# A change to a kernel

A Trainium2 kernel in Tile. Each change is traced through the code before it is run; then its result is given, and at the end why.

## The inputs

From the reference program:

~~~python
D_MODEL = 1024
BATCH = 1
SEQ = 512
DEPTH = 2
D_MIX = D_MODEL
CONV_W = D_MIX // 4
CONV_K = 31
POOL_W = D_MIX // 4
POOL_WINDOWS = (2, 4, 8, 16)
POOL_G = 4
POOL_GW = POOL_W // POOL_G
HEAD_DIM = 64
ATTN_W = D_MIX // 2
N_HEADS = ATTN_W // HEAD_DIM
IDX_HEADS = 4
IDX_DIM = 64
TOPK_MAX = 256
Q_BLOCK = 128
ROPE_THETA = 10000.0
PLE_DIM = 256
EPS = 1e-6
SPLITS = (CONV_W, CONV_W, CONV_W,
          POOL_W, POOL_W,
          ATTN_W, ATTN_W, ATTN_W, ATTN_W,
          IDX_HEADS * IDX_DIM, IDX_DIM, IDX_HEADS)
D_IN = 3 * CONV_W + 2 * POOL_W + 4 * ATTN_W + IDX_HEADS * IDX_DIM + IDX_DIM + IDX_HEADS
N_META = 16
H_A = 4
QK_NOPE = 128
QK_ROPE = 64
V_DIM = 128
Q_LORA = 256
KV_LORA = 128
H_B = 8
N_B = 64
RW = H_B * N_B
DECAY_LORA = 64
AAA_LORA = 64
GATE_LORA = 128
VRES_LORA = 32
RWKV_GN_EPS = 64e-5
MIX = H_A * V_DIM + RW
MLA_COLS = Q_LORA + KV_LORA + QK_ROPE
RWKV_COLS = 3 * RW + 2 * DECAY_LORA + 2 * AAA_LORA + GATE_LORA
IN_COLS = MLA_COLS + RWKV_COLS
def setup_inputs(seed=0):
    out = dict(first_inputs(seed))
    for name, value in second_inputs(seed + 1).items():
        if name != "x":
            out[name + "_2"] = value
    return out
def setup_inputs(seed=0):
    import zlib
    import numpy as np
    out = dict(_drawn_inputs(seed))
    spreads = {}
    factors = {'conv_dw_b': 4.052,
     'conv_ln_b': 8.0,
     'conv_pw_b': 4.11,
     'pool_b': 4.48,
     'mla_q_norm_2': 8.0,
     'mla_kv_norm_2': 4.697,
     'mla_out_norm_2': 6.317,
     'rwkv_w2_2': 4.129,
     'rwkv_k_k_2': 8.0,
     'rwkv_k_a_2': 4.715,
     'rwkv_gn_g_2': 8.0,
     'rwkv_gn_b_2': 8.0,
     'rwkv_v0_2': 3.174,
     'rwkv_v1_2': 2.749,
     'rwkv_v2_2': 2.78,
     'moe_b_group_2': 8.0,
     'moe_b_expert_2': 8.0}
    for name, (base, spread) in spreads.items():
        noise = np.random.default_rng([zlib.crc32(name.encode()), seed]).standard_normal(out[name].shape)
        drawn = base * np.exp(spread * noise) if base else spread * noise
        out[name] = __import__('jax').numpy.asarray(drawn.astype(out[name].dtype))
    for name, factor in factors.items():
        out[name] = (out[name] * factor).astype(out[name].dtype)
    return out
~~~

## The kernel

This version passes the check below. Parts that the changes do not touch are left out, as marked.

~~~python
import math
from contextlib import ExitStack
import numpy as np
import concourse.bass as bass
import concourse.tile as tile
from concourse import mybir
F32 = mybir.dt.float32
F32R = mybir.dt.float32r
I32 = mybir.dt.int32
AF = mybir.ActivationFunctionType
ALU = mybir.AluOpType
AX = mybir.AxisListType
PSUM = bass.MemoryType.PSUM
DRAM = bass.MemoryType.DRAM
D = 1024
S = 512
NM = 16
L2 = 528
HALF = 264
# ... lines 20 to 47 left out
TT = [(0, 16), (16, 128), (144, 128), (272, 128), (400, 128)]
# ... lines 49 to 51 left out
    for t, (t0, n) in enumerate(TT):
# ... lines 53 to 57 left out
def shape_constants2():
# ... lines 59 to 63 left out
    c["ident"] = np.eye(128, dtype=np.float32)
# ... lines 65 to 78 left out
        same = (i[:, None] // (2 * m)) == (i[None, :] // (2 * m))
# ... lines 80 to 84 left out
    for j in range(8):
        c[f"row{j}"] = ((r[:, None] // 8 == r[None, :] // 8) & (r[:, None] % 8 == j)).astype(np.float32)
# ... lines 87 to 116 left out
    P1[_k] = _o
    _o += _n
N_P1 = _o
def cols(v):
    return np.ascontiguousarray(v.reshape(-1, 128).T)
# ... lines 122 to 128 stand in the diff
def pack_p2(x, l):
    p = np.zeros((128, N_P2), np.float32)
    def put(k, v):
        c = cols(np.asarray(v).reshape(-1))
        p[:, P2[k]:P2[k] + c.shape[1]] = c
    for k, n in (("mup", "rwkv_mu_prev"), ("mun", "rwkv_mu_next"), ("w0", "rwkv_w0"), ("a0", "rwkv_a0"), ("k_k", "rwkv_k_k"),
# ... lines 135 to 140 stand in the diff
def pack_p1(x, l):
    b = x["b_in"][l]
    p = np.zeros((128, N_P1), np.float32)
    p[:, P1["b_in"]:P1["b_in"] + 28] = cols(b[:3584])
    p[:68, P1["b_ki"]] = b[3584:3652]
# ... lines 146 to 151 left out
class K:
    def __init__(self, tc, A, es):
        self.tc, self.nc, self.A = tc, tc.nc, A
        self.dr = es.enter_context(tc.tile_pool(name="dr", bufs=1, space=DRAM))
        self.g2 = None
        self.sb = None
        self.n = 0
    def pool(self, es, name, nps=6, nps2=1):
        self.sb = es.enter_context(self.tc.tile_pool(name=name, bufs=1))
        self.pp = es.enter_context(self.tc.tile_pool(name="p" + name, bufs=8, space=PSUM))
        self.nps, self.nps2 = nps, nps2
    def t(self, tag, shape, bufs, dt=F32):
        self.n += 1
        return self.sb.tile(list(shape), dt, tag=tag, name=f"{tag}_{self.n}", bufs=bufs)
    def ps(self):
        self.n += 1
        return self.pp.tile([128, 512], F32, tag="ps", name=f"ps_{self.n}", bufs=self.nps)
    def ps2(self):
        self.n += 1
        return self.pp.tile([128, 2, 512], F32, tag="ps2", name=f"ps2_{self.n}", bufs=self.nps2)
    def w8(self):
        return self.g_tile("w8", [128, 2304], self.NW)
# ... lines 174 to 177 left out
    def sm(self):
        return self.t("sm", [128, 8], 24)
    def c(self, name):
        o, n = self.where[name]
        return self.const[:, o:o + n]
    def constants(self, name, where, n):
        mk = self.t if self.g2 is None else self.g_tile
# ... lines 185 to 195 left out
    def rsq(self, out, src):
        self.nc.gpsimd.tensor_tensor(out, src, self.mhalf[:out.shape[0], :out.shape[1]], op=ALU.pow)
# ... lines 198 to 202 left out
    def evac(self, out, ps, eng="v"):
        if eng == "v":
            self.nc.vector.tensor_copy(out, ps)
        else:
            self.nc.scalar.activation(out, ps, AF.Copy)
# ... lines 208 to 241 left out
    def rms_rstd(self, tiles, eps):
        nc = self.nc
        n = len(tiles)
        ss, rs = self.sm(), self.sm()
# ... lines 246 to 252 left out
        ps = self.ps()
# ... lines 254 to 258 left out
        ps = self.ps()
# ... lines 260 to 273 left out
    def first_layer(self, l, h):
        nc, A = self.nc, self.A
# ... lines 276 to 283 left out
        rs = self.rms_rstd(h, 1e-6)
        grow = self.t("row4", [128, 1024], 1)
        nc.sync.dma_start(grow, A["norm_g"][l:l + 1].to_broadcast([128, 1024]))
        def normed(t):
            nt = self.b4()
            nc.vector.scalar_tensor_tensor(nt, h[t], rs[:, t:t + 1], grow, op0=ALU.mult, op1=ALU.mult)
            return nt
# ... lines 291 to 294 left out
        ps = self.zT(wk, 0, nT, 68)
# ... lines 296 to 387 left out
        def dense():
# ... lines 389 to 406 left out
            for j in range(2):
# ... lines 408 to 422 left out
                for half in range(2):
                    r = slice(half * 64, half * 64 + 64)
                    sm = sums[(2, 4, 8, 16)[2 * j + half]]
# ... lines 426 to 445 left out
            mean = self.a()[:, :S]
            nc.scalar.activation(mean, ps, AF.Copy, scale=1.0 / 256)
            sq = []
# ... lines 449 to 481 left out
        for t in range(4):
            nk = (t + 1) * 128
            for hp in range(4):
                mx, nb, sm, rc = self.sm(), self.sm(), self.sm(), self.sm()
# ... lines 486 to 495 left out
                for i in range(2):
                    nc.scalar.activation(pt[i][:, :nk], pt[i][:, :nk], AF.Exp, bias=nb[:, i:i + 1], scale=0.125,
                                         accum_out=sm[:, i:i + 1])
# ... lines 499 to 502 left out
                    nc.gpsimd.tensor_scalar(dg, self.c("ident"), rc[:, i:i + 1], 1.0, op0=ALU.mult, op1=ALU.mult)
# ... lines 504 to 521 left out
        for _ in fill or ():
# ... lines 523 to 538 left out
        hT = self.transposed(lambda t: h[t])
# ... lines 540 to 542 left out
        for c in range(4):
            wt = self.split_cols(A["ple_gate_w"][l], c * 256, 256)
            for t in range(4):
# ... lines 546 to 549 left out
                for kk in range(8):
                    self.mm3(pg[:, :256], [x[:, kk, t * 128:(t + 1) * 128] for x in hT], [x[:, kk] for x in wt], kk == 0, kk == 7)
                s = self.t("plt", [128, 256], 3)
                nc.scalar.activation(s, pg[:, :256], AF.Tanh, scale=0.5)
# ... lines 554 to 556 left out
    def psa(self, tag, bufs):
        self.n += 1
        return self.pp.tile([128, 512], F32, tag=tag, name=f"{tag}_{self.n}", bufs=bufs)
    def lnexp(self, ps, scale, eps, n):
# ... lines 561 to 563 left out
        nc.scalar.activation(r[:p], ps[:, :n], AF.Ln, scale=scale, bias=self.eps_tiles[eps][:p])
        nc.scalar.activation(r[:p], r[:p], AF.Exp, scale=-0.5)
# ... lines 566 to 578 left out
    NU, NBIG = (12, 12), 21
    nu = 11
    AHEAD = 300
    def u(self):
        return self.t("u", [128, 576], self.nu)
    def big(self):
        return self.t("big", [128, 1152], self.NBIG)
    def gy(self):
        return self.g_tile("gy", [128, 2, L2], 4)
    def g_tile(self, tag, shape, bufs, dt=F32):
        self.n += 1
        return self.g2.tile(list(shape), dt, tag=tag, name=f"{tag}_{self.n}", bufs=bufs)
    def h_tile(self):
        return self.t("h", [128, 1024], 5)
    def row_tile(self):
        return self.t("row", [128, 1024], 2)
    def row(self, src, n=1024):
# ... lines 596 to 633 stand in the diff
        pi = self.t("posi", [128, 512], 1, I32)
        nc.sync.dma_start(pi, self.A["positions"].to_broadcast([128, 512]))
        a, k, m = self.u()[:, :L2], self.u()[:, :L2], self.u()[:, :L2]
        nc.vector.tensor_copy(a[:, NM:], pi)
        nc.vector.tensor_scalar(a[:, NM:], a[:, NM:], float(NM), None, op0=ALU.add)
        nc.vector.tensor_copy(a[:, :NM], self.c("iota32")[:, :NM])
# ... lines 640 to 643 left out
        nc.vector.tensor_scalar(k, k, magic, None, op0=ALU.subtract)
# ... lines 645 to 649 left out
        lim = 3.1415925
        nc.vector.tensor_scalar(k, a, math.pi / 2, None, op0=ALU.add)
        nc.vector.tensor_scalar(m, k, lim, -2 * math.pi, op0=ALU.is_gt, op1=ALU.mult)
        nc.vector.tensor_tensor(k, k, m, op=ALU.add)
        for j, x in enumerate((k, a)):
# ... lines 655 to 674 stand in the diff
            for x in range(2):
                self.nc.tensor.matmul(ps[x][:m, :HALF], a, b[:, x * HALF:(x + 1) * HALF],
                                      start=start and k == 0, stop=stop and k == len(lhs) - 1)
        return ps
    def lnexp2(self, ps, scale, eps, out=None):
        nc = self.nc
        r = self.u()[:, :L2] if out is None else out
        for x in range(2):
            nc.scalar.activation(r[:, x * HALF:(x + 1) * HALF], ps[x][:, :HALF], AF.Ln, scale=scale,
                                 bias=self.eps_tiles[eps])
        nc.scalar.activation(r, r, AF.Exp, scale=-0.5)
        return r
    def pc(self, name, i=0, half=False):
        p = self.ph2 if half else self.pv2
        return p[:, P2[name] + i:P2[name] + i + 1]
    def proj_weights(self, l, tiles):
        wt = self.w8()[:, :2048].rearrange("p (j k c) -> p j k c", j=2, k=8)
        for j, i in enumerate(tiles):
# ... lines 693 to 695 left out
    def proj_tile(self, w, hT):
        return self.halves([w[:, k] for k in range(8)], hT, ps=[self.sc(), self.sc()])
    def sc(self):
        return self.psa("sc", 3)
    def both(self, out, ps):
        self.nc.scalar.activation(out[:, :HALF], ps[0][:, :HALF], AF.Copy)
        self.nc.vector.tensor_copy(out[:, HALF:], ps[1][:, :HALF])
    def shifted(self, i, w, hT):
        nc = self.nc
        ps = self.proj_tile(w, hT)
# ... lines 706 to 708 left out
        nc.vector.scalar_tensor_tensor(u[:, 1:], p[:, :-1], self.pc("mup", i), u[:, 1:], op0=ALU.mult, op1=ALU.add)
        nc.vector.scalar_tensor_tensor(u[:, :-1], p[:, 1:], self.pc("mun", i), u[:, :-1], op0=ALU.mult, op1=ALU.add)
# ... lines 711 to 713 left out
    def fill(self, l, hT, hs, yd, od, tiles):
        nc = self.nc
        att = self.dr.tile([2, 2, 128, L2], F32, tag="att", name=f"att_{l}", bufs=1)
        for i in range(1, 4):
            for xs in ((i, 4 + i), (8 + i,)):
                if xs[0] in self.done:
                    continue
                ws = self.proj_weights(l, [4 + x for x in xs])
                for x, w in zip(xs, ws):
                    self.shifted(x, w, hT)
                    self.done.add(x)
                    yield 7.2
            if i == 1:
                for j in range(2):
                    ws = self.proj_weights(l, [2 * j, 2 * j + 1])
                    for x, w in enumerate(ws):
                        z = self.u()[:, :L2]
                        ps = self.proj_tile(w, hT)
# ... lines 732 to 735 left out
        yield from self.mla(l, yd, 0 not in tiles)
        yield from self.out_parts(l, hs, yd, od, tiles)
    def rope2(self, z, o, cos, sin):
        nc = self.nc
        ps = self.halves([self.c("swap")], [z])
        w = self.u()[:, :L2]
        for x in range(2):
            xs = slice(x * HALF, (x + 1) * HALF)
# ... lines 744 to 746 left out
    def rms_rows(self, tiles, gains, width):
        nc = self.nc
        sq = [self.u()[:, :L2] for _ in tiles]
# ... lines 750 to 755 left out
        nc, A = self.nc, self.A
# ... lines 757 to 794 left out
        for t, (t0, n) in enumerate(TT):
# ... lines 796 to 806 left out
    def mla(self, l, yd, last):
# ... lines 808 to 813 left out
        def scores(h, t):
            t0, n = TT[t]
            ps, o = self.sc(), self.mslot * 160
            self.mslot = (self.mslot + 1) % 3
            qn, kn = qks[h][:, 0], qks[h][:, 1]
# ... lines 819 to 823 left out
            sm, p = self.sm(), self.u()
# ... lines 825 to 834 left out
            nc.gpsimd.tensor_scalar(dg[:n, :n], self.c("ident")[:n, :n], sm[:n, 3:4], 1.0, op0=ALU.mult, op1=ALU.mult)
            return ps, o + 2 * NM, p, dg
        def values(h, t, ps, o, p, dg):
            t0, n = TT[t]
# ... lines 839 to 857 left out
        for i, (h, t) in enumerate(units):
            if t == units[0][1]:
                hc = slice(h * 128, (h + 1) * 128)
                v0, v = self.t("v0", [NM, 128], 2), self.u()[:, :512].rearrange("p (t c) -> p t c", t=4)
# ... lines 862 to 877 left out
            nc.vector.scalar_tensor_tensor(out, out, self.pc("on", h), s, op0=ALU.mult, op1=ALU.mult)
# ... lines 879 to 896 left out
        nc, A = self.nc, self.A
# ... lines 898 to 902 left out
        ps = [self.ps(), self.ps()]
# ... lines 904 to 909 left out
    def mixers(self, l, hT, hs, yd, od, tiles):
        nc = self.nc
        self.rw = self.dr.tile([12, 128, L2], F32, tag="rw", name=f"rw_{l}", bufs=1)
        self.mu0 = self.t("mu0", [128, 15], 1)
        mup, mun = [self.pv2[:, P2[k]:P2[k] + 15] for k in ("mup", "mun")]
        nc.vector.tensor_tensor(self.mu0, mup, mun, op=ALU.add)
        nc.vector.tensor_scalar(self.mu0, self.mu0, -1.0, 1.0, op0=ALU.mult, op1=ALU.add)
        if l == 0:
            self.vfirst = self.dr.tile([4, 128, L2], F32, tag="vfirst", name="vfirst", bufs=1)
        first = (12, 0, 4, 8, 13, 14) if l == 0 else (12, 0, 4, 13, 8, 9, 10, 11, 14)
        low = [None] * 3
        self.side = self.dr.tile([5, 128, L2], F32, tag="side", name=f"side_{l}", bufs=1)
        self.done = set()
        for j in range(0, len(first), 2):
            for i, w in zip(first[j:j + 2], self.proj_weights(l, [4 + x for x in first[j:j + 2]])):
                u = self.shifted(i, w, hT)
# ... lines 926 to 930 left out
                if i == 14:
                    nc.scalar.activation(u, u, AF.Tanh, scale=0.5)
# ... lines 933 to 937 left out
        pairs = [self.rwkv_pair(l, i, low, self.v2, self.vlow, yd) for i in range(4)]
        fill = self.fill(l, hT, hs, yd, od, tiles)
# ... lines 940 to 942 left out
        while fill is not None or any(x != "end" for x in state):
            n += self.RATE
            while fill is not None and (n > 0 or all(x == "end" for x in state)):
                c = next(fill, "end")
                if c is None:
# ... lines 948 to 952 left out
            for i, g in enumerate(pairs):
# ... lines 954 to 961 left out
            self.ended = next((i for i, x in enumerate(state) if x != "end"), 4)
    ORDER = ("wait", "go", "invert", "double", "chain", "end")
    RULES = {"wait": lambda a, b: a in ("invert", "double", "chain", "end") and b in ("chain", "end"),
             "go": lambda a, b: True,
             "invert": lambda a, b: a in ("double", "chain", "end") and b in ("chain", "end"),
# ... lines 967 to 973 stand in the diff
        idc = self.c("ident")
        wl = self.t("wl", [128, 2, 2, 128], 1)
        nc.gpsimd.memset(wl, 0.0)
        for j, k in enumerate(("rwkv_w2", "rwkv_a2")):
# ... lines 978 to 989 left out
        else:
# ... lines 991 to 993 left out
            for x in range(2):
                nc.scalar.activation(t[:, x * HALF:(x + 1) * HALF], ps[x][:, :HALF], AF.Tanh, scale=0.5,
                                     bias=self.pc("v0", i, True))
            nc.vector.tensor_tensor(vf, vf, V, op=ALU.subtract)
# ... lines 998 to 1000 left out
        nc.vector.tensor_scalar(kk, Kk, self.pc("k_k", i), None, op0=ALU.mult)
        nc.scalar.activation(s, kk, AF.Square)
        rs = self.lnexp2(self.halves([self.c("ones64")], [s]), 1.0, 1e-12)
        nc.vector.tensor_tensor(kk, kk, rs, op=ALU.mult)
# ... lines 1005 to 1008 left out
        nc.vector.tensor_scalar(fk, self.pc("k_a", i, True), -1.0, 1.0, op0=ALU.mult, op1=ALU.add)
        Pe = self.t("pe", [128, 9, 2], 2)
        def chunk(x, o):
            if o is None:
                return x[:, :16]
            return x[:, 16:].rearrange("p (c n) -> p c n", n=64)[:, o::2]
        for d in range(2):
# ... lines 1016 to 1019 left out
            for j, (dst, nm) in enumerate(((lw[:, 48:], "w0"), (a, "a0"))):
                ps = self.halves([wl[:, j, d]], [low[j]])
                for x in range(2):
                    nc.scalar.activation(dst[:, x * HALF:(x + 1) * HALF], ps[x][:, :HALF], AF.Tanh, scale=0.5,
                                         bias=self.pc(nm, d * 4 + i, True))
# ... lines 1025 to 1031 left out
            nc.gpsimd.tensor_tensor(lw, c, lw, op=ALU.subtract)
            nc.scalar.activation(P, c, AF.Exp)
            nc.scalar.activation(c, c, AF.Exp, scale=-1.0)
            nc.scalar.activation(lw, lw, AF.Exp)
            nc.vector.tensor_scalar(kd, a, self.pc("k_a", i, True), fk, op0=ALU.mult, op1=ALU.add)
# ... lines 1037 to 1060 left out
        ps = self.halves([self.c("ones64")], [bonus])
        for x in range(2):
            xs = slice(x * HALF, (x + 1) * HALF)
# ... lines 1064 to 1067 left out
        ps, p8 = self.ps(), self.ps()
# ... lines 1069 to 1084 left out
        D, E = [self.t(x, [128, 2, 9, 8], 2) for x in ("d8", "e8")]
# ... lines 1086 to 1088 left out
        for d in range(2):
# ... lines 1090 to 1093 left out
            for hh in range(2):
                hs = slice(hh * 64, hh * 64 + 64)
# ... lines 1096 to 1116 left out
            for hh in range(2):
                hs = slice(hh * 64, hh * 64 + 64)
# ... lines 1119 to 1172 left out
        def products(g, left, right):
            ps = self.ps()
            for b in self.blocks(g):
                q, _, o = self.place(*b)
                nc.tensor.matmul(ps[q * 64:q * 64 + 64, o:o + 64], left(*b), right(*b), start=True, stop=True)
            return ps
        def rows(s, hh):
            q = hh if s == 8 else (s + 1) % 2
            return slice(q * 64, q * 64 + 64)
# ... lines 1182 to 1185 left out
        for lev in range(3, 6):
# ... lines 1187 to 1200 left out
            last = lev == 5
# ... lines 1202 to 1218 left out
        pc, py = self.ps(), self.ps()
# ... lines 1220 to 1222 left out
        for s in range(9):
# ... lines 1224 to 1226 left out
            with self.tc.high_priority(offset=self.AHEAD):
                if s:
# ... lines 1229 to 1238 left out
                    else:
                        for d, hh in four:
                            hs = slice(hh * 64, hh * 64 + 64)
# ... lines 1242 to 1250 left out
                for d, hh in four:
                    hs = slice(hh * 64, hh * 64 + 64)
# ... lines 1253 to 1261 left out
                if s == 8:
                    for hh in range(2):
                        hs = slice(hh * 64, hh * 64 + 64)
                        nc.scalar.activation(UV[hs, 8, :, hs], pu[hs, :128].rearrange("p (d n) -> p d n", d=2), AF.Copy, scale=-1.0)
                else:
                    nc.scalar.activation(UV[qs, s].rearrange("p d n -> p (d n)"), pu[qs, :256], AF.Copy, scale=-1.0)
                    for d, hh in four:
                        hs = slice(hh * 64, hh * 64 + 64)
                        nc.tensor.matmul(pH[hs, d * 64:d * 64 + 64], BT[d][:, s, hs], UV[:, s, d, hs], start=True, stop=True)
                    for hh in range(2):
                        hs = slice(hh * 64, hh * 64 + 64)
                        nc.vector.tensor_tensor(Hn[hs, :, hs], Hn[hs, :, hs], pH[hs].rearrange("p (d n) -> p d n", d=2), op=ALU.add)
            for hh in range(2):
                hs = slice(hh * 64, hh * 64 + 64)
# ... lines 1276 to 1283 left out
                if s == 8:
                    mm = [(UV[:, 0, 0, hs], GC[0][:, hh, 0, 48:]), (UV[:, 8, 1, hs], GC[1][:, hh, 8, 48:]),
                          (H[:, 1, hs], kr[1][:, 1, 48:64])]
                    for j, (a, b) in enumerate(mm):
                        nc.tensor.matmul(p0[hs], a, b, start=j == 0, stop=j == 2)
# ... lines 1289 to 1292 left out
        nc.scalar.activation(y[:, :NM], p0, AF.Copy)
        nc.vector.tensor_copy(y[:, NM:], py)
        yield
        ps = self.halves([self.c("ones64")], [y])
        m = self.u()[:, :L2]
        for x in range(2):
            nc.scalar.activation(m[:, x * HALF:(x + 1) * HALF], ps[x][:, :HALF], AF.Copy, scale=1.0 / 64)
        nc.vector.tensor_tensor(y, y, m, op=ALU.subtract)
        nc.scalar.activation(m, y, AF.Square)
        self.lnexp2(self.halves([self.c("ones64")], [m]), 1.0 / 64, 64e-5, m)
        nc.vector.scalar_tensor_tensor(y, y, self.pc("gn_g", i), m, op0=ALU.mult, op1=ALU.mult)
# ... lines 1304 to 1306 left out
        nc.vector.scalar_tensor_tensor(y, y, self.pc("gn_b", i), bonus, op0=ALU.add, op1=ALU.add)
        wg = self.t("wg", [128, 128], 2)
        nc.sync.dma_start(wg, A["rwkv_g2"][l][:, cs])
        ps = self.halves([wg], [gate])
        for x in range(2):
            xs = slice(x * HALF, (x + 1) * HALF)
            nc.vector.tensor_tensor(y[:, xs], ps[x][:, :HALF], y[:, xs], op=ALU.mult)
        nc.sync.dma_start(yd[4 + i], y)
    ALPHA = 4.0 ** 0.25
    def out_parts(self, l, hs, yd, od, tiles):
# ... lines 1317 to 1320 left out
        for j in range(7):
            if j % 2 == 0:
                y = self.gy()
            nc.sync.dma_start(y[:, j % 2], yd[j])
            yT.append(y[:, j % 2])
        for c in range(4):
            wt = self.load_cols(self.A["w_out_2"][l][:896], c * 256, 256, kt=7)
            for t in tiles:
                t0, n = TT[t]
                x = self.u()[:, :256]
                nc.sync.dma_start(x[:n], hs[t0:t0 + n, c * 256:c * 256 + 256])
                ps = self.ps()
                for kk in range(7):
                    nc.tensor.matmul(ps[:n, :256], yT[kk][:, t0:t0 + n], wt[:, kk], start=kk == 0, stop=kk == 6)
                nc.vector.scalar_tensor_tensor(x[:n], x[:n], self.ALPHA, ps[:n, :256], op0=ALU.mult, op1=ALU.add)
                nc.sync.dma_start(od[t0:t0 + n, c * 256:c * 256 + 256], x[:n])
                yield 3.1
    def out_rest(self, l, yd, od, tiles):
        nc, A = self.nc, self.A
        h = [self.h_tile() if t in tiles else None for t in range(5)]
        w = self.rows()
        nc.sync.dma_start(w, A["w_out_2"][l][896:])
        y = self.gy()[:, 0]
        nc.sync.dma_start(y, yd[7])
        for t in tiles:
# ... lines 1346 to 1394 stand in the diff
        def first_of(eq, iota, w, tag):
            v = self.t(tag + "v", [128, 5, w], 1)
            nc.vector.tensor_scalar(v, eq, -1000.0, 1000.0, op0=ALU.mult, op1=ALU.add)
            nc.vector.tensor_tensor(v, v, iota[:, None, :w].to_broadcast([128, 5, w]), op=ALU.add)
# ... lines 1399 to 1401 left out
        def one_hot(ix, iota, w, tag):
            o = self.t(tag, [128, 5, w], 1)
            nc.vector.tensor_tensor(o, iota[:, None, :w].to_broadcast([128, 5, w]), bc(ix, w), op=ALU.is_equal)
# ... lines 1405 to 1408 left out
        nc.vector.tensor_reduce(gm, lg[:, :, :4], axis=AX.X, op=ALU.max)
        nc.vector.tensor_tensor(eq, lg[:, :, :4], bc(gm, 4), op=ALU.is_equal)
        gi = first_of(eq, io8, 4, "gi")
        nc.vector.tensor_tensor(ge, lg[:, :, :4], bc(gm, 4), op=ALU.subtract)
# ... lines 1413 to 1416 left out
        for t in range(5):
            nc.vector.tensor_tensor(el4[:, t], lg[:, t, 4:].rearrange("p (g e) -> p g e", g=4),
                                    gsel[:, t, :, None].to_broadcast([128, 4, 8]), op=ALU.mult)
# ... lines 1420 to 1425 left out
        nc.vector.tensor_tensor(x8, el, bc(m1, 8), op=ALU.subtract)
# ... lines 1427 to 1433 left out
        gt = self.t("gate", [128, 2, 5], 1)
        nc.vector.tensor_tensor(m2, m2, m1, op=ALU.subtract)
        nc.scalar.activation(m2, m2, AF.Exp)
        nc.vector.tensor_tensor(es, es, gs, op=ALU.mult)
        nc.vector.reciprocal(gt[:, 0], es)
        nc.vector.tensor_tensor(gt[:, 1], m2, gt[:, 0], op=ALU.mult)
        OH = self.t("oh2", [128, 2, 5, 32], 1)
        for k, ix in enumerate((i1, i2)):
            e = s5(f"ex{k}")
            nc.vector.scalar_tensor_tensor(e, gi, 8.0, ix, op0=ALU.mult, op1=ALU.add)
            nc.vector.tensor_tensor(OH[:, k], io32[:, None].to_broadcast([128, 5, 32]), bc(e, 32), op=ALU.is_equal)
# ... lines 1445 to 1448 left out
        if tiles[0] == 0:
            nc.tensor.matmul(rank[:, 0], self.c("tri")[:NM], oh[:NM, 0], start=True, stop=True)
# ... lines 1451 to 1453 left out
        if tiles[0] == 0:
            for t in range(1, 5):
                nc.tensor.matmul(rank[:, t], ones[:NM], oh[:NM, 0], start=False, stop=t == 4)
        T = slice(tiles[0], 5)
        nt = len(tiles)
        slots = self.c("slots").rearrange("p (k c t) -> p k c t", k=2, c=2)
        what = self.rows()[:, :640].rearrange("p (k t c e) -> p k t c e", k=2, t=5, c=2)
# ... lines 1461 to 1463 left out
        ohr, pf, rk = self.t("ohr", [128, 2, 5, 32], 1), self.t("pf", [128, 2, 5], 1), self.rows()[:, :640].rearrange("p (k t r) -> p k t r", k=2, t=5)
# ... lines 1465 to 1467 left out
        for k in range(2):
            nc.vector.tensor_tensor(rk[:, k, T], self.c("iota64")[:, None].to_broadcast([128, nt, 64]),
                                    pf[:, k, T, None].to_broadcast([128, nt, 64]), op=ALU.is_equal)
        ps = self.ps()[:, :32].rearrange("p (c j) -> p c j", c=2)
        all_ = [(t, k) for t in tiles for k in range(2)]
        for q in range(2):
            for t, k in all_:
                n = TT[t][1]
                nc.tensor.matmul(ps[q * 64:q * 64 + 64], rk[:n, k, t], what[:n, k, t, :, q::2],
# ... lines 1477 to 1482 stand in the diff
            nc.vector.memset(x, 0.0)
            nc.gpsimd.indirect_dma_start(out=x, out_offset=None, in_=hd[:, :],
                                         in_offset=bass.IndirectOffsetOnAxis(ap=idx[:, j, 0:1], axis=0),
                                         bounds_check=L2 - 1, oob_is_err=False)
            xT = self.t("hTr", [128, 8, 128], 2)
# ... lines 1488 to 1492 left out
                                               in_=y, in_offset=None, bounds_check=2 * L2 - 1, oob_is_err=False)
            for p in prev:
                tc.declare_no_dep(ins.ins, p.ins, reason="other rows")
            prev.append(ins)
# ... lines 1497 to 1515 stand in the diff
        for i, t in enumerate(tiles):
            m = TT[t][1]
            nc.tensor.matmul(ps[:, :32], self.c("ones")[:m], oh[:m, t], start=i == 0, stop=i == len(tiles) - 1)
        cnt, nb, pre = [self.t(x, [128, 32], 1) for x in ("cnt", "nb", "pre")]
        nc.vector.tensor_copy(cnt, ps[:, :32])
        nc.vector.tensor_scalar(nb, cnt, float(self.CAP), None, op0=ALU.is_gt)
        for th in range(self.CAP + 128, L2, 128):
            nc.vector.scalar_tensor_tensor(nb, cnt, float(th), nb, op0=ALU.is_gt, op1=ALU.add)
        nc.vector.tensor_tensor_scan(pre, self.c("ones")[:, :32], nb, 0.0, op0=ALU.mult, op1=ALU.add)
# ... lines 1525 to 1531 left out
        nc.vector.tensor_tensor(more[:, 1:2], self.c("iotap"), more[:, 1:2], op=ALU.subtract)
# ... lines 1533 to 1536 left out
        lst = self.dr.tile([self.EXTRA, 4], I32, tag="lst", name=f"lst_{l}", bufs=1)
        nc.sync.dma_start(lst, mi[:self.EXTRA])
        n = nc.values_load(mi[0:1, 3:4], min_val=0, max_val=self.EXTRA)
        tab = self.dr.tile([ROWS * 32, 2], I32, tag="tab", name=f"tab_{l}", bufs=1)
        tv = tab.rearrange("(r c) two -> c r two", c=32)
        with tc.If(n > 0):
            none = self.t("w8m", [128, 2048], self.W8M)[:, :ROWS // 2].bitcast(I32)
# ... lines 1544 to 1549 left out
            for k in range(2):
                pl, ex = self.sm()[:, :5], self.sm()[:, :5]
                nc.vector.tensor_tensor(OH[:, k], OH[:, k], self.c("iota32")[:, None].to_broadcast([128, 5, 32]), op=ALU.mult)
# ... lines 1553 to 1556 left out
            for t in tiles:
                m = TT[t][1]
                for k in range(2):
# ... lines 1560 to 1562 left out
                    for p in prev:
                        tc.declare_no_dep(ins.ins, p.ins, reason="other rows")
                    prev.append(ins)
            with tc.For_i(0, n, 1) as i:
# ... lines 1567 to 1572 left out
                x = self.rows()
                nc.vector.memset(x, 0.0)
                nc.gpsimd.indirect_dma_start(out=x, out_offset=None, in_=hd[:, :],
# ... lines 1576 to 1603 left out
        ps = self.ps()
        for k in range(2):
            nc.tensor.transpose(ps[:, k * 128:(k + 1) * 128], a[:, k * 128:(k + 1) * 128], self.c("ident"))
# ... lines 1607 to 1617 left out
    W8M = 11
    def rows(self):
        return self.gy().rearrange("p a b -> p (a b)")[:, :1024]
# ... lines 1621 to 1626 left out
    def expert_pair(self, xT, w1, w3, w2):
# ... lines 1628 to 1636 left out
        for n in range(2):
# ... lines 1638 to 1642 left out
            self.evac(y[:, n * 512:n * 512 + 512], ps, "va"[n])
        return y
def host_arrays(x):
# ... lines 1646 to 1653 left out
    a["final_norm_g"] = x["final_norm_g"][None]
    a["meta"] = x["meta_tokens_2"]
# ... lines 1656 to 1663 left out
    for k in ("rwkv_w2", "rwkv_a2"):
        a[k] = x[k + "_2"].reshape(2, 128, 512)
    for k in ("rwkv_g2", "rwkv_v1", "rwkv_v2", "ln1_g", "ln1_b", "ln2_g", "ln2_b", "moe_w1", "moe_w3", "moe_w2"):
        a[k] = x[k + "_2"]
    a["w_in_2"], a["w_out_2"] = w, x["w_out_2"]
    a["moe_wr"] = np.concatenate([x["moe_w_group_2"], x["moe_w_expert_2"]], 2)
    a["moe_br"] = np.concatenate([x["moe_b_group_2"], x["moe_b_expert_2"]], 1)
    return {k: np.ascontiguousarray(v) for k, v in a.items()}
def program(tc, A, out):
    nc = tc.nc
    with ExitStack() as es:
        k = K(tc, A, es)
        with ExitStack() as e1:
            k.pool(e1, "b1", 3, 0)
            h1 = k.first_block()
            fin = k.dr.tile([S, D], F32, tag="fin", name="fin", bufs=1)
            for t in range(4):
                nc.sync.dma_start(fin[t * 128:(t + 1) * 128], h1[t])
        k.g2 = es.enter_context(tc.tile_pool(name="g2", bufs=1))
        k.constants("const2", W2C, CONST2.shape[1])
        with ExitStack() as e2:
            k.pool(e2, "b2")
            h1 = []
            for t in range(4):
# ... lines 1688 to 1715 stand in the diff
    arrays = host_arrays({k: np.asarray(v) for k, v in inputs.items()})
    nc = bacc.Bacc("TRN2", target_bir_lowering=False, num_devices=1)
    A, given = {}, {}
    for name, a in arrays.items():
        A[name] = nc.dram_tensor(f"in_{name}_dram", a.shape, mybir.dt.from_np(a.dtype), kind="ExternalInput").ap()
        given[f"in_{name}_dram"] = a
    out = nc.dram_tensor("out_0_dram", (S, D), F32, kind="ExternalOutput").ap()
# ... lines 1723 to 1725 left out
    return r.results[0]["out_0_dram"].reshape(1, S, D)
~~~

## The check

Each version is built for the chip and then run in the instruction-level simulator with its race detector on. The run must end, and the outputs must be finite and agree with the reference within bounds. A version can fail by a data race, a semaphore race, a deadlock, NaN or inf, wrong values, a read of memory that it has not written, or a refusal by the build. The simulator fills memory that was never written with NaN and refuses most reads of bytes that still belong to an earlier tile. Tile gives a tile its slot at its first write; tiles of one tag take their slots in the order in which the code first writes them, while other ready work may be reordered; a deadlock over slots is found when the kernel is built.

## Change 1, to the kernel above

~~~diff
--- before.py
+++ after.py
@@ -122,7 +122,7 @@
 P2 = {}
 _o = 0
 for _k, _n in (("mup", 15), ("mun", 15), ("w0", 8), ("a0", 8), ("k_k", 4), ("k_a", 4), ("r_k", 4), ("gn_g", 4),
-               ("gn_b", 4), ("v0", 4), ("qn", 2), ("kvn", 1), ("on", 4)):
+               ("gn_b", 4), ("v0", 4), ("qn", 2), ("kvn", 1), ("on", 4), ("n1g", 8), ("n1b", 8), ("ng", 8), ("nb", 8)):
     P2[_k] = _o
     _o += _n
 N_P2 = _o
@@ -135,6 +135,9 @@
                  ("k_a", "rwkv_k_a"), ("r_k", "rwkv_r_k"), ("gn_g", "rwkv_gn_g"), ("gn_b", "rwkv_gn_b"),
                  ("qn", "mla_q_norm"), ("kvn", "mla_kv_norm"), ("on", "mla_out_norm")):
         put(k, x[n + "_2"][l])
+    for k in "gb":
+        put("n1" + k, x[f"ln1_{k}_2"][l])
+        put("n" + k, x[f"ln2_{k}_2"][l - 1] if l else x[f"emb_ln_{k}_2"])
     if l:
         put("v0", x["rwkv_v0_2"][l - 1])
     return p
@@ -596,38 +599,41 @@
         r = self.row_tile()
         self.nc.sync.dma_start(r[:, :n], src.to_broadcast([128, n]))
         return r
-    LAST = (2, 4)
-    def layer_norm(self, x, n, g, b, last=False):
-        nc = self.nc
-        st, mv, rs = self.t("bnst", [128, 12], 3), self.sm(), self.sm()
-        for i in range(2):
-            nc.vector.bn_stats(st[:n, 6 * i:6 * i + 6], x[:n, 512 * i:512 * i + 512])
-        nc.vector.bn_aggr(mv[:n, :2], st[:n].rearrange("p (a b) -> p a b", a=2))
-        nc.gpsimd.tensor_scalar(rs[:n, :1], mv[:n, 1:2], 1.0, 1e-5, op0=ALU.mult, op1=ALU.add)
-        self.rsq(rs[:n, 1:2], rs[:n, :1])
-        nc.vector.scalar_tensor_tensor(x[:n], x[:n], mv[:n, :1], g[:n], op0=ALU.subtract, op1=ALU.mult)
-        if last:
-            nc.vector.scalar_tensor_tensor(x[:n], x[:n], rs[:n, 1:2], b[:n], op0=ALU.mult, op1=ALU.add)
-        else:
-            nc.scalar.activation(x[:n], x[:n], AF.Copy, scale=rs[:n, 1:2])
-            nc.gpsimd.tensor_tensor(x[:n], x[:n], b[:n], op=ALU.add)
+    def normed(self, q, x, n, st):
+        nc = self.nc
+        mean, sq, va, rs = [st[:n, i:i + 1] for i in range(2, 6)]
+        nc.vector.tensor_scalar(mean, st[:n, 0:1], st[:n, 1:2], -1.0 / D, op0=ALU.add, op1=ALU.mult)
+        nc.scalar.activation(q[:n], x[:n], AF.Square, bias=mean, accum_out=sq)
+        nc.gpsimd.tensor_scalar(va, sq, 1.0 / D, 1e-5, op0=ALU.mult, op1=ALU.add)
+        self.rsq(rs, va)
+        nc.vector.tensor_scalar(q[:n], x[:n], mean, rs, op0=ALU.add, op1=ALU.mult)
+    def scaled(self, out, q, n, g, b, fast=False):
+        nc = self.nc
+        nc.vector.tensor_tensor(out[:n], q[:n], g[:n], op=ALU.mult)
+        (nc.vector if fast else nc.gpsimd).tensor_tensor(out[:n], out[:n], b[:n], op=ALU.add)
     def embed(self, h1):
         nc, A = self.nc, self.A
         fg = self.row(A["final_norm_g"])
         rs = self.rms_rstd(h1, 1e-6)
-        h = [self.h_tile() for _ in TT]
-        nc.sync.dma_start(h[0][:NM], A["meta"])
-        for t in range(4):
-            nc.vector.scalar_tensor_tensor(h[t + 1], h1[t], rs[:, t:t + 1], fg, op0=ALU.mult, op1=ALU.mult)
         g, b = self.row(A["emb_g"]), self.row(A["emb_b"])
+        hT, hs = self.hT_tiles(), self.rows_in_dram(0)
         for t, (t0, n) in enumerate(TT):
-            self.layer_norm(h[t], n, g, b, t in self.LAST)
-        return h
-    def spill(self, h, j):
-        hs = self.dr.tile([L2, D], F32, tag=f"hs{j}", name=f"hs{j}", bufs=1)
-        for t, (t0, n) in enumerate(TT):
-            self.nc.sync.dma_start(hs[t0:t0 + n], h[t][:n])
-        return hs
+            x, q, st = self.t("h", [128, 1024], 3), self.t("q", [128, 1024], 3), self.sm()
+            nc.vector.memset(st[:, :2], 0.0)
+            if t:
+                nc.vector.scalar_tensor_tensor(x, h1[t - 1], rs[:, t - 1:t], fg, op0=ALU.mult, op1=ALU.mult, accum_out=st[:, 0:1])
+            else:
+                nc.sync.dma_start(x[:n], A["meta"])
+                nc.scalar.activation(q[:n], x[:n], AF.Copy, accum_out=st[:n, 0:1])
+            self.normed(q, x, n, st)
+            self.transposed2(hT, q, t)
+            self.scaled(x, q, n, g, b)
+            nc.sync.dma_start(hs[t0:t0 + n], x[:n])
+        return [hT[k // 2][:, k % 2] for k in range(8)], hs
+    def rows_in_dram(self, j):
+        return self.dr.tile([L2, D], F32, tag=f"hs{j}", name=f"hs{j}", bufs=1)
+    def hT_tiles(self):
+        return [self.gy() for _ in range(4)]
     def angles(self):
         nc = self.nc
         self.csd = self.dr.tile([2, 128, L2], F32, tag="csd", name="csd", bufs=1)
@@ -655,20 +661,21 @@
             nc.vector.tensor_scalar(x, x, lim, -lim, op0=ALU.min, op1=ALU.max)
             nc.scalar.activation(x, x, AF.Sin)
             nc.sync.dma_start(self.csd[j], x)
-    def transposed2(self, h, tiles=range(5)):
-        nc = self.nc
-        hT = [self.gy() for _ in range(4)]
-        for t in tiles:
-            t0, n = TT[t]
-            for g in range(2):
-                ps = self.ps()
-                for k in range(4):
-                    nc.tensor.transpose(ps[:, k * n:(k + 1) * n], h[t][:n, (4 * g + k) * 128:(4 * g + k + 1) * 128],
-                                        self.c("ident")[:n, :n])
-                for j in range(2):
-                    self.evac(hT[2 * g + j][:, :, t0:t0 + n],
-                              ps[:, 2 * j * n:(2 * j + 2) * n].rearrange("p (k c) -> p k c", k=2), "va"[j])
-        return [hT[k // 2][:, k % 2] for k in range(8)]
+    def transposed2(self, hT, q, t):
+        nc = self.nc
+        t0, n = TT[t]
+        for g in range(2):
+            ps = self.ps()
+            for k in range(4):
+                nc.tensor.transpose(ps[:, k * n:(k + 1) * n], q[:n, (4 * g + k) * 128:(4 * g + k + 1) * 128],
+                                    self.c("ident")[:n, :n])
+            for k in range(4):
+                i = 4 * g + k
+                o, z = hT[i // 2][:, i % 2, t0:t0 + n], ps[:, k * n:(k + 1) * n]
+                if k % 2:
+                    nc.scalar.activation(o, z, AF.Identity, scale=self.pc("ng", i), bias=self.pc("nb", i))
+                else:
+                    nc.vector.tensor_scalar(o, z, self.pc("ng", i), self.pc("nb", i), op0=ALU.mult, op1=ALU.add)
     def halves(self, lhs, rhs, m=128, start=True, stop=True, ps=None):
         ps = ps or [self.ps(), self.ps()]
         for k, (a, b) in enumerate(zip(lhs, rhs)):
@@ -967,7 +974,7 @@
              "double": lambda a, b: a in ("chain", "end") and b == "end",
              "chain": lambda a, b: True}
     PS = (4, 0)
-    RATE = 3.4
+    RATE = 3.8
     def rwkv_pair(self, l, i, low, v2, vlow, yd):
         nc, A = self.nc, self.A
         cs = slice(i * 128, (i + 1) * 128)
@@ -1346,49 +1353,58 @@
             t0, n = TT[t]
             nc.sync.dma_start(h[t][:n], od[t0:t0 + n])
         g, b = self.row(A["ln1_g"][l:l + 1]), self.row(A["ln1_b"][l:l + 1])
+        wr, wg = self.t("wr", [128, 8, 36], 1), self.t("wrg", [128, 8, 36], 1)
+        nc.sync.dma_start(wr, A["moe_wr"][l].rearrange("(k p) c -> p k c", p=128))
+        br = self.t("br", [128, 2], 1)
+        nc.sync.dma_start(br[:36, 0:1], A["moe_br"][l].rearrange("(c o) -> c o", o=1))
+        gain = self.pv2[:, P2["n1g"]:P2["n1g"] + 8]
+        nc.gpsimd.tensor_tensor(wg, wr, gain[:, :, None].to_broadcast([128, 8, 36]), op=ALU.mult)
+        ps = self.ps()
+        for k in range(8):
+            nc.tensor.matmul(ps[:36, :1], wr[:, k], self.pc("n1b", k), start=k == 0, stop=k == 7)
+        nc.vector.tensor_tensor(br[:36, 1:2], br[:36, 0:1], ps[:36, :1], op=ALU.add)
+        lg = self.t("lg", [128, 5, 36], 1)
+        nc.gpsimd.memset(lg, 0.0)
+        hd = self.dr.tile([L2, D], F32, tag="hd", name=f"hd_{l}", bufs=1)
         for t in tiles:
             t0, n = TT[t]
+            st, q = self.sm(), self.rows()
             for x in range(2):
                 ps, xs = self.ps(), slice(x * 512, x * 512 + 512)
                 nc.tensor.matmul(ps[:n], y[:, t0:t0 + n], w[:, xs], start=True, stop=True)
-                nc.vector.tensor_tensor(h[t][:n, xs], h[t][:n, xs], ps[:n], op=ALU.add)
-            self.layer_norm(h[t], n, g, b, t in self.LAST)
-        return h
-    def second_params(self, l):
-        nc = self.nc
-        self.nu = self.NU[l]
+                nc.vector.scalar_tensor_tensor(h[t][:n, xs], ps[:n], 1.0, h[t][:n, xs], op0=ALU.mult, op1=ALU.add,
+                                               accum_out=st[:n, x:x + 1])
+            self.normed(q, h[t], n, st)
+            hT = self.t("hTr", [128, 8, 128], 2)
+            for g4 in range(2):
+                ps = self.ps()
+                for k in range(4):
+                    nc.tensor.transpose(ps[:, k * n:(k + 1) * n], q[:n, (4 * g4 + k) * 128:(4 * g4 + k + 1) * 128],
+                                        self.c("ident")[:n, :n])
+                self.evac(hT[:, 4 * g4:4 * g4 + 4, :n], ps[:, :4 * n].rearrange("p (k c) -> p k c", k=4), "va"[g4])
+            ps = self.ps()
+            for k in range(8):
+                nc.tensor.matmul(ps[:36, :n], wg[:, k], hT[:, k, :n], start=k == 0, stop=k == 7)
+            lT = self.t("lgT", [36, 128], 2)
+            nc.scalar.activation(lT[:, :n], ps[:36, :n], AF.Identity, bias=br[:36, 1:2])
+            nc.tensor.transpose(ps[:n, 256:292], lT[:, :n], self.c("ident")[:36, :36])
+            nc.vector.tensor_copy(lg[:n, t], ps[:n, 256:292])
+            self.scaled(h[t], q, n, g, b)
+            nc.sync.dma_start(hd[t0:t0 + n], h[t][:n])
+        if tiles[0]:
+            nc.sync.dma_start(hd[:NM], h[1][:NM])
+        return h, hd, lg
+    def next_params(self, l):
+        nc = self.nc
         self.pv2 = self.g_tile("pv2", [128, N_P2], 2)
         self.ph2 = self.g_tile("ph2", [128, N_P2], 2)
         nc.sync.dma_start(self.pv2, self.A["p2"][l])
         nc.vector.tensor_scalar(self.ph2, self.pv2, 0.5, None, op0=ALU.mult)
     CAP = 64
     EXTRA = 16
-    def moe(self, l, h, tiles):
+    def moe(self, l, h, hd, lg, tiles, out=None):
         nc, tc, A = self.nc, self.tc, self.A
-        alpha = self.ALPHA
-        hd = self.dr.tile([L2, D], F32, tag="hd", name=f"hd_{l}", bufs=1)
         zd = self.dr.tile([2 * L2, D], F32, tag="zd", name=f"zd_{l}", bufs=1)
-        for t, (t0, n) in enumerate(TT):
-            nc.sync.dma_start(hd[t0:t0 + n], h[t if t in tiles else 1][:n])
-        wr = self.t("wr", [128, 8, 36], 1)
-        nc.sync.dma_start(wr, A["moe_wr"][l].rearrange("(k p) c -> p k c", p=128))
-        br = self.t("br", [128, 36], 1)
-        nc.sync.dma_start(br, A["moe_br"][l:l + 1].to_broadcast([128, 36]))
-        lg = self.t("lg", [128, 5, 36], 1)
-        nc.gpsimd.memset(lg, 0.0)
-        for t in tiles:
-            t0, n = TT[t]
-            hT = self.t("hTr", [128, 8, 128], 2)
-            for g in range(2):
-                ps = self.ps()
-                for k in range(4):
-                    nc.tensor.transpose(ps[:, k * n:(k + 1) * n], h[t][:n, (4 * g + k) * 128:(4 * g + k + 1) * 128],
-                                        self.c("ident")[:n, :n])
-                self.evac(hT[:, 4 * g:4 * g + 4, :n], ps[:, :4 * n].rearrange("p (k c) -> p k c", k=4), "va"[g])
-            ps = self.ps()
-            for k in range(8):
-                nc.tensor.matmul(ps[:n, :36], hT[:, k, :n], wr[:, k], start=k == 0, stop=k == 7)
-            nc.vector.tensor_tensor(lg[:n, t], ps[:n, :36], br[:n], op=ALU.add)
         s5 = lambda tag: self.t(tag, [128, 5], 1)
         def bc(x, *sh):
             return x[:, :, None].to_broadcast([128, 5, *sh]) if len(sh) == 1 else x[:, :, :, None].to_broadcast([128, 5, *sh])
@@ -1477,6 +1493,8 @@
                                  start=(t, k) == all_[0], stop=(t, k) == all_[-1])
         idx = self.t("idx", [128, 16, 2], 1, I32)
         nc.vector.tensor_scalar(idx.rearrange("p j c -> p c j"), ps, float(NOROW), None, op0=ALU.add)
+        for t in tiles:
+            nc.scalar.activation(h[t][:TT[t][1]], h[t][:TT[t][1]], AF.Copy, scale=self.ALPHA)
         prev = []
         for j in range(16):
             x = self.rows()
@@ -1497,19 +1515,25 @@
         self.overflow(l, oh, OH, pf, hd, zd, tiles)
         g, b = self.row(A["ln2_g"][l:l + 1]), self.row(A["ln2_b"][l:l + 1])
         zv = zd.rearrange("(t k) d -> t (k d)", k=2)
+        if out is None:
+            hT, hs = self.hT_tiles(), self.rows_in_dram(1)
+            self.next_params(l + 1)
         for t in tiles:
             t0, n = TT[t]
-            z = self.t("w8m", [128, 2048], self.W8M)
+            z, st = self.t("w8m", [128, 2048], self.W8M), self.sm()
             nc.sync.dma_start(z[:n], zv[t0:t0 + n])
-            nc.scalar.activation(h[t][:n], h[t][:n], AF.Copy, scale=alpha)
+            nc.vector.memset(st[:, :2], 0.0)
             for k in range(2):
-                zk = z[:n, k * D:(k + 1) * D]
-                if k and t % 2:
-                    nc.scalar.activation(zk, zk, AF.Copy, scale=gt[:n, k, t:t + 1])
-                    nc.gpsimd.tensor_tensor(h[t][:n], h[t][:n], zk, op=ALU.add)
-                else:
-                    nc.vector.scalar_tensor_tensor(h[t][:n], zk, gt[:n, k, t:t + 1], h[t][:n], op0=ALU.mult, op1=ALU.add)
-            self.layer_norm(h[t], n, g, b, t in self.LAST)
+                nc.vector.scalar_tensor_tensor(h[t][:n], z[:n, k * D:(k + 1) * D], gt[:n, k, t:t + 1], h[t][:n],
+                                               op0=ALU.mult, op1=ALU.add, **(dict(accum_out=st[:n, 0:1]) if k else {}))
+            q = z[:, :D]
+            self.normed(q, h[t], n, st)
+            if out is None:
+                self.transposed2(hT, q, t)
+            self.scaled(h[t], q, n, g, b, t == 4)
+            nc.sync.dma_start((out if out is not None else hs)[t0 - (NM if out is not None else 0):][:n], h[t][:n])
+        if out is None:
+            return [hT[k // 2][:, k % 2] for k in range(8)], hs
     def overflow(self, l, oh, OH, pf, hd, zd, tiles):
         nc, tc, A = self.nc, self.tc, self.A
         ps = self.ps()
@@ -1688,28 +1712,24 @@
                 x = k.b4()
                 nc.sync.dma_start(x, fin[t * 128:(t + 1) * 128])
                 h1.append(x)
-            h = k.embed(h1)
-            hT = k.transposed2(h)
-            hs = k.spill(h, 0)
+            k.next_params(0)
+            hT, hs = k.embed(h1)
             k.angles()
         for l in range(2):
             last = l == 1
             tiles = list(range(1 if last else 0, 5))
             with ExitStack() as e2:
                 k.pool(e2, f"a{l}", *k.PS)
-                k.second_params(l)
+                k.nu = k.NU[l]
                 yd = k.dr.tile([8, 128, L2], F32, tag="yd", name=f"yd_{l}", bufs=1)
                 od = k.dr.tile([L2, D], F32, tag="od", name=f"od_{l}", bufs=1)
                 k.mixers(l, hT, hs, yd, od, tiles)
             with ExitStack() as e2:
                 k.pool(e2, f"m{l}")
-                h = k.out_rest(l, yd, od, tiles)
-                k.moe(l, h, tiles)
+                h, hd, lg = k.out_rest(l, yd, od, tiles)
+                r = k.moe(l, h, hd, lg, tiles, out if last else None)
                 if not last:
-                    hT = k.transposed2(h)
-                    hs = k.spill(h, 1)
-        for t in range(4):
-            nc.sync.dma_start(out[t * 128:(t + 1) * 128], h[t + 1])
+                    hT, hs = r
 def kernel(**inputs):
     import concourse.bacc as bacc
     from concourse.bass_utils import run_bass_kernel_spmd
~~~

### Trace

1. The diff, hunk by hunk.
 - `P2` gains `n1g`, `n1b`, `ng`, `nb`, 8 columns each, and `pack_p2` fills them.
 - `layer_norm` becomes `normed` plus `scaled`. `embed` becomes a streaming loop with tags `h` (3) and `q` (3), beside `row` (2), `sm` and four `gy`. `spill` becomes `rows_in_dram`.
 - `transposed2` handles one tile, with gain and bias in the evacuation.
 - `RATE` goes from 3.4 to 3.8.
 - `out_rest` now computes the router logits (`wr`, `wrg`, `br`, `lg`, `hTr`, `lgT`) and writes `hd`; `q` comes from `rows()`, tag `gy`. `second_params` becomes `next_params`.
 - `moe` takes `h, hd, lg`, scales `h` by ALPHA earlier, and ends with a per-tile norm, transpose and store to `hs` or `out`.
 - `program` calls `next_params(0)` before `embed`.

2. `P2` width. Old: 15+15+8+8+4·6+2+1+4 = 77; new: 109. `put` takes `cols` of a 1024-vector, which is [128, 8], matching the 8 columns. `pv2` and `ph2` have 2 buffers each, so the growth is 32·4·4 = 512 bytes per partition. Which layer's parameters does each reader see? `next_params(0)` comes before `embed`, whose `ng` at l=0 is the embedding norm. `moe(0)` calls `next_params(1)` before its `transposed2`, and `ng` at l=1 is `ln2` of layer 0. `out_rest(l)` runs with layer l's `n1g`. Those agree.

3. `normed` arithmetic. `mean = (st0 + st1)·(-1/D)` is minus the mean; `Square` with `bias=mean` gives the squared deviation, and `accum_out=sq` sums it. `q = (x + mean)·rs`. At t≥1 of `embed`, `st[:, :2]` is zeroed by a memset and column 0 then receives the accumulator; at t=0 a `Copy` accumulates the sum. The Trainium skill states that ACTIVATE has an accumulator output and applies scale and bias before the function. All columns read have been written; values are consistent.

4. `embed`, tag `row`. Three tiles of it are asked for: `fg = self.row(A["final_norm_g"])`, then `g, b = self.row(A["emb_g"]), self.row(A["emb_b"])`. The tag has two slots: `return self.t("row", [128, 1024], 2)`. First writes are the DMAs, in the order fg, g, b. So fg and g take the two slots, and b's DMA needs one of them released. When is either released?
 - g is read by `scaled` for every t up to 4, so it is held through the whole loop.
 - fg is read by `scalar_tensor_tensor(x, h1[t - 1], rs[:, t - 1:t], fg, ...)` at t = 1, 2, 3 and 4. Its release follows the t=4 instruction.
 In the old code all four fg reads stood before the first use of g and b, into five `h` tiles, so fg was released without any help from b. Now the fg reads are interleaved with `scaled`, which reads b. Whether this closes depends on the slots of x.

5. `embed`, tag `h`, 3 slots: `self.t("h", [128, 1024], 3)`.
 - t=0: x0 is first written by the DMA from `meta`, slot 1. Its last accesses are `scaled`'s add of b and the DMA to `hs`, after that add.
 - t=1: x1, slot 2, written by the fg product. Its release also needs the add of b.
 - t=2: x2, slot 3, likewise.
 - t=3: x3 is first written by the fg product. All three slots are taken; one comes free only after `out + b` and the store for some t in 0..2.
 Could an x be released before b arrives? `scaled` does `tensor_tensor(out, q, g, mult)` and then `tensor_tensor(out, out, b, add)` on the same `x`, and the store reads the sum. No x is released without b.

6. Closing the chain of step 5: b's DMA waits for fg's release; fg's release needs the products at t=3 and t=4; the t=3 product needs a slot of `h`; that slot needs the add of b for t=0, 1 or 2; that add needs b's DMA. Could reordering break it? First writes within `row` stay in code order, and even with b ahead of g, fg and b would hold the slots while g is needed by the same `scaled`, so the count still falls short. Could t=3 and t=4 run without a slot? No. With five `h` slots the chain would open; the printed count is 3.

7. Do `q` or PSUM matter to this chain? q0 to q2 are released after the multiplication by g, which does proceed, so q adds no cycle. The PSUM tiles of `transposed2` are evacuated using `pv2`, already loaded. Neither frees an `h` slot.

8. `out_rest`, tag `gy`, 4 slots. `w` and `y` stay live through the loop; `q` of each t takes one of the remaining two. q's readers (transposes, `scaled`) need g and b, which are the only two `row` tiles there. That closes, since slots come from a free pool.

9. `moe` end. `hT_tiles` takes four `gy` after the last `rows()` of `overflow`. `next_params(1)` takes the second slot of `pv2`. For the last layer tiles start at 1, so `out[t0 - 16:]` begins at row 0 and ends at 512. `hd[:NM]` is filled from `h[1]` there, as before. The router folds gain into `wg` and bias into `br`, and the logits come from normalised `q`, which matches x·wr.

10. New operands: GpSimd additions touch only SBUF (`wg`, `sm` columns, `scaled`), in line with the skill's rule that GpSimd cannot access PSUM. The transposed logits at columns 256 to 292 share a bank with the matmul at 0 to 127, but wait for `lT`, which is the activation's read of that bank.

11. Forecast. The slot cycle in `embed` (fg, b and the three `h` tiles) is certain on every schedule, and it arises before any data is computed. Nothing printed elsewhere fails earlier. The build should report a deadlock over slots in pool `b2`.

Verdict before the run: it deadlocks (chance of passing: 4 in 100).

### Result

The version deadlocked.

~~~text
DeadlockException: Deadlock detected!
Tile row_1335_6767 (needed by I-6768, InstDMACopy from kernel.py::600) is waiting for a slot of tag 'row' of pool 'b2' (bufs=2); all of that tag's slots are held by row_1327_6751, row_1334_6765.
Tile h_1355_6868 (needed by I-6872, InstTensorScalarPtr from kernel.py::624) is waiting for a slot of tag 'h' of pool 'b2' (bufs=3); all of that tag's slots are held by h_1340_6774, h_1345_6806, h_1350_6837.
Tile w8_1397_7138 (needed by I-7139, InstDMACopy from kernel.py::701) is waiting for a slot of tag 'w8' of pool 'g2' (bufs=3); all of that tag's slots are held by w8_1370_6971, w8_1379_7026, w8_1388_7081.
If the tiles on a line above must be live at the same time, raise bufs= for their tag or give some of them another tag.
  line 1743, in kernel: with tile.TileContext(nc) as tc:
~~~

## Trying a fix

Steps 4 to 6 found it. Tag row (bufs=2) is held by row_1327_6751, fg, and row_1334_6765, g; row_1335_6767 is b. The three h holders are x0 to x2, and h_1355_6868 is x3. A repair must keep fg off row; tag q can spare a slot without adding space.

~~~diff
--- before.py
+++ after.py
@@ -614,5 +614,6 @@
     def embed(self, h1):
         nc, A = self.nc, self.A
-        fg = self.row(A["final_norm_g"])
+        fg = self.t("q", [128, 1024], 3)
+        nc.sync.dma_start(fg, A["final_norm_g"].to_broadcast([128, 1024]))
         rs = self.rms_rstd(h1, 1e-6)
         g, b = self.row(A["emb_g"]), self.row(A["emb_b"])
~~~

With g and b alone on row, b loads at once, each x is released after its store, and x3 and x4 get slots. fg holds one slot of q, leaving two; each q is released after its transposes and the product with g, neither of which waits for a later tile. No space is added. The risk is a second fault hidden by the deadlock, in the rewritten router or the end of moe. Chance of passing: 80 in 100.

The patched version passed the check.

The run confirms that with `fg` off tag `row` the kernel builds and passes the check; the patched version was not run on a chip. The patch cures the fault and keeps the streaming loop. It gives up one of the three `q` slots until the t=4 product has read `fg`, so fewer tiles may overlap. The try says that a repair must keep `fg` off tag `row`, which is too strict: by step 6, five `h` slots in `embed` would also open the chain, and so would a third slot for tag `row`, which lets `b` load beside `fg` and `g`. No run tested either, and both need more space.

## Why change 1 failed

The rule that decides the case has two halves. The section on the check gives the first: a tile takes its slot at its first write. The other is that the slot is freed only after the tile's last access, which the message bears out.

The old `embed` was protected because it had five `h` tiles and made all four `fg` products before the first use of `g` and `b`, so `fg` was released without help from `b`.

On a chip. The build stops while the instructions are being ordered, so no program exists and nothing reaches a chip.

The trace in hindsight. The forecast of a deadlock over slots in pool `b2` was right, and steps 4 to 6 decided it. Step 8 is loose in one point: of the readers of `q` that it lists, only `scaled` needs `g` and `b`, while the transposes do not; its conclusion stands. The `w8` line of the message is not in the trace and is likely downstream, since `proj_weights` loads for projections that need `hT`. The patched version passed, so the check found no second fault behind the deadlock, in line with steps 7 to 10.

To carry over. When a separate pass is merged into a streaming loop, list every tile that now lives through the whole loop under its tag, and check the count against that tag's slots together with the slots of the tiles that must be freed for the next trip.
